# A change to a kernel

A Trainium2 kernel in Tile. Each change is traced through the code before it is run; then its result is given, and at the end why.

## The inputs

From the reference program:

~~~python
D_MODEL = 2048
BATCH = 1
SEQ = 512
DEPTH = 1
CHUNK = 64
MEM_TOKENS = 256
NORM_EPS = 1e-6
GDN_HEAD_DIM = 128
GDN_WIDTH = D_MODEL // 2
GDN_HEADS = GDN_WIDTH // GDN_HEAD_DIM
GDN_CONV = 4
GDN_COLS = 4 * GDN_WIDTH + 2 * GDN_HEADS
RWKV_HEAD_DIM = 64
RWKV_WIDTH = D_MODEL - GDN_WIDTH
RWKV_HEADS = RWKV_WIDTH // RWKV_HEAD_DIM
RWKV_DECAY_RANK = 64
RWKV_AAA_RANK = 64
RWKV_GATE_RANK = 160
RWKV_GN_EPS = 64e-5
RWKV_COLS = 3 * RWKV_WIDTH + RWKV_DECAY_RANK + RWKV_AAA_RANK + RWKV_GATE_RANK
IN_PROJ_COLS = GDN_COLS + RWKV_COLS
XA_HEADS = 4
XA_HEAD_DIM = D_MODEL // XA_HEADS
D_FF = 4 * D_MODEL
kernel_name = "hybrid_gdn_rwkv7_xattn_block"
~~~

The reference program's inputs, by name, type and shape:

~~~text
x: float32 [1, 512, 2048]
mem: float32 [1, 256, 2048]
norm_mix: float32 [1, 2048]
w_in: float32 [1, 2048, 7472]
gdn_conv_w: float32 [1, 4, 3072]
gdn_A_log: float32 [1, 8]
gdn_dt_bias: float32 [1, 8]
gdn_norm_w: float32 [1, 128]
rwkv_mu: float32 [1, 3360]
rwkv_w0: float32 [1, 1024]
rwkv_w2: float32 [1, 64, 1024]
rwkv_a0: float32 [1, 1024]
rwkv_a2: float32 [1, 64, 1024]
rwkv_g2: float32 [1, 160, 1024]
rwkv_k_k: float32 [1, 1024]
rwkv_k_a: float32 [1, 1024]
rwkv_r_k: float32 [1, 16, 64]
rwkv_ln_w: float32 [1, 1024]
rwkv_ln_b: float32 [1, 1024]
w_out: float32 [1, 2048, 2048]
norm_xattn: float32 [1, 2048]
norm_mem: float32 [1, 2048]
xattn_wq: float32 [1, 2048, 2048]
xattn_wk: float32 [1, 2048, 2048]
xattn_wv: float32 [1, 2048, 2048]
xattn_wo: float32 [1, 2048, 2048]
norm_mlp: float32 [1, 2048]
mlp_w_up: float32 [1, 2048, 8192]
mlp_w_down: float32 [1, 8192, 2048]
norm_final: float32 [2048]
~~~

## The kernel

This version passes the check below. Parts that the changes do not touch are left out, as marked.

~~~python
import math
from contextlib import ExitStack
import numpy as np
import concourse.bass as bass
import concourse.tile as tile
from concourse import mybir
F32 = mybir.dt.float32
F32R = mybir.dt.float32r
AF = mybir.ActivationFunctionType
ALU = mybir.AluOpType
AX = mybir.AxisListType
PSUM = bass.MemoryType.PSUM
DRAM = bass.MemoryType.DRAM
P = 128
T = 512
M = 256
KD = 16
# ... lines 18 to 59 left out
def build(tc, I, out):
    nc = tc.nc
    V, S, GP, PE = nc.vector, nc.scalar, nc.gpsimd, nc.tensor
    es = ExitStack()
    pc = es.enter_context(tc.tile_pool(name="pc", bufs=1))
    pd = es.enter_context(tc.tile_pool(name="pd", bufs=1, space=DRAM))
    ps = es.enter_context(tc.tile_pool(name="ps", bufs=1, space=PSUM))
    pw = es.enter_context(tc.tile_pool(name="pw", bufs=1))
    pa = es.enter_context(tc.tile_pool(name="pa", bufs=1))
    pq_cm = tc.tile_pool(name="pq", bufs=1)
    pq = pq_cm.__enter__()
    prm = pc.tile([P, NPRM], F32, name="prm")
    nc.sync.dma_start(prm, I["prm"])
    NC0 = 256
    cst0 = pc.tile([P, NC0], F32, name="cst0")
    cst = pq.tile([P, NCST - NC0], F32, name="cst")
    def K(name):
        o, w = CST[name]
        return cst0[:, o:o + w] if o < NC0 else cst[:, o - NC0:o - NC0 + w]
    def col(name, i=0):
        o, w = PRM[name]
        return prm[:, o + i:o + i + 1]
    def cols(name):
        o, w = PRM[name]
        return prm[:, o:o + w]
    ident, ones = K("ident"), K("ones")
    def cbias(v, nm):
        t = pc.tile([P, 1], F32, name=f"cb_{nm}")
        V.memset(t, float(v))
        return t
    b_eps6 = cbias(1e-6, "e6")
    b_gn = cbias(64e-5, "gn")
    b_one = cbias(1.0, "one")
# ... lines 93 to 100 stand in the diff
    def split(src, hi, lo, gain=None):
        if gain is None:
            S.copy(hi, src)
            V.tensor_tensor(out=lo, in0=src, in1=hi.bitcast(F32), op=ALU.subtract)
        else:
            S.activation(hi, src, AF.Copy, scale=gain)
            V.scalar_tensor_tensor(out=lo, in0=src, scalar=gain, in1=hi.bitcast(F32),
                                   op0=ALU.mult, op1=ALU.subtract)
    NWR, NWS, NY = 3, 2, 4
    wcnt, scnt = [0], [0]
    def wraw():
        wcnt[0] += 1
        return tile_of(pw, [P, 1024], F32, "wraw", f"wraw{wcnt[0]}", NWR)
    def wsplit():
        scnt[0] += 1
        return (tile_of(pw, [P, 1024], F32R, "whi", f"whi_{scnt[0]}", NWS),
                tile_of(pw, [P, 1024], F32R, "wlo", f"wlo_{scnt[0]}", NWS))
    def wload(src):
        raw = wraw()
        nc.sync.dma_start(raw if len(src.shape) == 2 else raw.rearrange("p (a b) -> p a b", b=P), src)
        hi, lo = wsplit()
        split(raw, hi, lo)
        return hi, lo
    def gemm(pt, wsrc, nk, hi, lo):
        for h in range(nk // 8):
            wh, wl = wload(wsrc[:, h * 1024:(h + 1) * 1024] if nk > 8 else wsrc)
            for kk in range(8):
                k = h * 8 + kk
                sl = slice(kk * P, (kk + 1) * P)
                mm(pt, wh[:, sl], hi[k], start=(k == 0), stop=False)
                mm(pt, wh[:, sl], lo[k], start=False, stop=False)
                mm(pt, wl[:, sl], hi[k], start=False, stop=(k == nk - 1))
    clock = dict.fromkeys(("PE", "DVE", "ACT", "POOL", "SP"), 0.0)
# ... lines 134 to 136 left out
    def tile_of(pool, shape, dt, tag, nm, bufs):
        t = pool.tile(shape, dt, tag=tag, name=nm, bufs=bufs)
# ... lines 139 to 147 left out
    class Lane:
        def __init__(self, eng, key, wait=0.0, margin=0.0):
            self.eng, self.key, self.slack = eng, key, (wait, margin)
        def __getattr__(self, nm):
            def op(*a, **k):
                aps = [x for x in list(a) + [k[n] for n in sorted(k) if n != "out"] if isinstance(x, bass.AP)]
                out = k["out"] if "out" in k else aps.pop(0)
                return self.key, nm, getattr(self.eng, nm), a, k, out, aps, self.slack
            return op
    SL, SM = Lane(nc.sync, "SP", wait=6000.0), Lane(nc.sync, "SP", margin=2500.0)
    DV, AC, GS, TE, SY = (Lane(e, k) for e, k in ((V, "DVE"), (S, "ACT"), (GP, "POOL"), (PE, "PE"), (nc.sync, "SP")))
    def cost(op):
        eng, nm, _, a, k, out, ins, _ = op
        n = out.free_size()
        if eng == "PE":
            l = ins[0]
            if l.dtype == F32R:
                return n * 0.417 + (13.3 if state["shape"] is None else 120.0)
            sh = (l.partition_size(), l.free_size())
            sw = 0 if state["shape"] == sh or sh == (128, 128) else 100
            if nm == "transpose":
                return sw + (110 if sh[0] > 64 else 40)
            if sh == (64, 64):
                return sw + (32 if op[5].tensor.name[:2] in ("ri", "gi", "pa", "pv", "pu", "pw", "pk", "po", "pp") else 59)
# ... lines 172 to 174 left out
        if eng == "DVE":
            if nm == "memset":
                return 60 + 0.3 * n
            if nm == "tensor_scalar":
                return 210 + 0.45 * n
            if nm == "tensor_tensor_scan":
                return 90 + 2.2 * n
            return 190 + 1.05 * n if nm == "scalar_tensor_tensor" else 154 + 1.05 * n
# ... lines 183 to 186 left out
        if eng == "POOL":
            return 116 + 0.75 * n if nm == "memset" else 235 + 2.3 * n
        return 100.0
    def start(op):
        eng, out = op[0], where(op[5])
        t = clock[eng]
        for b, log in [(where(i), landed) for i in op[6]] + [(out, landed), (out, seen)]:
            x, by = log.get(b, (0.0, eng))
            if eng == "SP" and by == "DMA" and b == out and log is landed:
# ... lines 196 to 198 left out
    def issue(op):
        eng, nm, f, a, k, out, ins, slack = op
# ... lines 201 to 211 left out
        if eng == "PE":
# ... lines 213 to 222 left out
    def chain(gen, rank, done=None):
        chains.append([gen, rank, done, None, None])
    def after(*ev):
        return lambda: ev in events
    def run():
        while chains:
            best = None
            for c in list(chains):
                while c[3] is None:
                    if c[4] is not None:
# ... lines 233 to 237 left out
                    except StopIteration:
                        chains.remove(c)
                        if c[2] is not None:
# ... lines 241 to 244 left out
                    else:
                        c[3] = r if isinstance(r, list) else [r]
                if c[3] is None:
                    continue
                t = max(start(o) for o in c[3])
                key = (t + (0 if c[3][0][0] == "PE" else 150 * c[1]), c[1])
                if best is None or key < best[0]:
                    best = (key, c)
            if best is None:
                assert not chains or any(c[4] is None or c[4]() for c in chains), "stuck"
# ... lines 255 to 259 left out
    def rsq_(o, x, scale, eps, bias=None):
        yield AC.activation(o, x, AF.Ln, bias=eps, scale=scale)
        if bias is None:
# ... lines 263 to 265 left out
    def split_(src, hi, lo, gain=None):
        if gain is None:
            yield AC.copy(hi, src)
            yield DV.tensor_tensor(out=lo, in0=src, in1=hi.bitcast(F32), op=ALU.subtract)
        else:
            yield AC.activation(hi, src, AF.Copy, scale=gain)
            yield DV.scalar_tensor_tensor(out=lo, in0=src, scalar=gain, in1=hi.bitcast(F32),
                                          op0=ALU.mult, op1=ALU.subtract)
    lock = []
    def sums_(pt, which, sq):
        yield lambda: not lock
        lock.append(pt)
        hi, lo = (tile_of(pm, [P, 512], F32R, t, f"{t}_{pt.tensor.name}", 1) for t in ("sumh", "suml"))
        yield from split_(sq, hi, lo)
        yield TE.matmul(pt, which, lo, start=True, stop=False)
        yield TE.matmul(pt, which, hi, start=False, stop=True)
        lock.pop()
    def act_tile(nm, dt=F32R):
        return tile_of(pa, [P, 512], dt, "act", nm, 32)
# ... lines 285 to 291 left out
    def tl(tag, w=512, bufs=1, shape=None):
        cnt[0] += 1
        return tile_of(pm, shape or [P, w], F32, tag, f"{tag}_{cnt[0]}", bufs)
# ... lines 295 to 299 left out
    mem4 = [I["memT"][:, k4 * 4:k4 * 4 + 4, :] for k4 in range(4)]
    NSQ = (50, 51, 52, 53)
    wq = [("w", I["w_in"][n][:, h * 1024:(h + 1) * 1024]) for h in range(2) for n in range(2)]
    for n in range(2, NIN):
        wq += [("s", mem4[j]) for j in range(4) if n == NSQ[j]]
        wq += [("w", I["w_in"][n][:, h * 1024:(h + 1) * 1024]) for h in range(2)]
    kpo = [(0, 0), (1, 0), (0, 1), (1, 1)] + [(n, h) for n in range(2, KD) for h in range(2)]
    hk = [("w", I["wk"][n][:, h * 1024:(h + 1) * 1024]) for n, h in kpo]
    wq += [("m", m) for m in mem4[:3]] + hk[:1] + [("m", mem4[3])] + hk[1:]
    wq += [("w", I["wqT"][n][:, g * 1024:(g + 1) * 1024]) for n in range(KD) for g in range(2)]
    NKP, NKQ = 2 * NIN, 2 * NIN + 2 * KD
    raws, halves, used, whole, piece = {}, {}, set(), set(), {}
# ... lines 312 to 320 left out
    def loader():
        w = nm = 0
        for i, (kind, _) in enumerate(wq):
            yield lambda: i in raws
            if kind == "w":
                if w in (2, 3):
                    hi, lo = (tile_of(pm, [P, 1024], F32R, t, f"w{t}", 1) for t in ("BK", "AR", "GA", "GB")[2 * w - 4:2 * w - 2])
                else:
                    prev = w - 4 if w in (4, 5) else w - NWS
                    if prev >= 0:
                        yield lambda: prev in used
# ... lines 332 to 340 left out
            else:
                yield from (memory if kind == "m" else squares)(nm % 4, raws[i])
                nm += 1
# ... lines 344 to 347 left out
    def consts():
        yield lambda: len(xr) == KD
        yield SY.dma_start(cst0, I["cst"][:, 0:NC0])
        yield SY.dma_start(cst, I["cst"][:, NC0:])
# ... lines 352 to 360 left out
    def half(i):
# ... lines 362 to 366 left out
    def xload(k):
        xr[k] = tl(("gq", "gk", "gv", "gz", "gkn", "gqn", "gEs", "gEG", "gqd", "gAq", "gkt", "tA", "E2", "k", "kp", "Kt")[k])
        return SY.dma_start(xr[k], I["xT"][:, k, :])
    def xin():
        for k in range(KD):
            hi, lo = act_tile(f"xhi{k}"), act_tile(f"xlo{k}")
            yield from split_(xr[k], hi, lo, col("norm_mix", k))
            xhi.append(hi)
            xlo.append(lo)
            if k + XA < KD:
                yield xload(k + XA)
    def xsum():
        yield AC.activation(rstd[:, 0:1], b_one, AF.Ln)
        for k in range(KD):
            yield lambda: len(xhi) > k
            if k == 0:
                yield AC.activation(acc, xr[k], AF.Square)
            else:
                sq = short()
                yield AC.activation(sq, xr[k], AF.Square)
                yield DV.tensor_tensor(out=acc, in0=acc, in1=sq, op=ALU.add)
        yield after("consts")
        pt = psb("pss", "scr", 1)
        yield TE.matmul(pt, ones, acc, start=True, stop=True)
# ... lines 391 to 415 left out
    def gemm_(pts, his, los, first, nk=KD, left=None):
        w = len(pts)
        for h in range(nk // 8):
            for j in range(w):
                yield half(first + h * w + j)
            for kk in range(8):
                k = h * 8 + kk
                sl = slice(kk * P, (kk + 1) * P)
# ... lines 424 to 436 left out
    def projections():
# ... lines 438 to 451 left out
            pt = psb(f"py{n}", "mm", 2)
# ... lines 453 to 456 left out
        for i, (n, h) in enumerate(kpo):
            if h == 0:
                yield after("kp", n - 2) if n >= 2 else after("py", NIN - 1)
                kpt[n] = psb(f"kp{n}", "mm", 2)
# ... lines 461 to 463 left out
            for k in range(8 * h, 8 * h + 8):
                yield lambda: len(mhl) > k
                sl = slice(k % 8 * P, k % 8 * P + P)
# ... lines 467 to 475 left out
        for i in range(2 * KD):
# ... lines 477 to 480 left out
            pts = [psb(f"kq{n}_{g}_{hh}", ("mm", "mg")[hh], 2) for hh in range(2)]
            for hh, pt in enumerate(pts):
                for d in range(4):
                    k = g * 8 + hh * 4 + d
                    sl = slice((hh * 4 + d) * P, (hh * 4 + d + 1) * P)
# ... lines 486 to 507 left out
        for hh, pt in enumerate(pts):
# ... lines 509 to 573 left out
        pt = psb("prt", "scg", 1)
# ... lines 575 to 580 left out
    TAU = [0] * 4 + [1] * 4
# ... lines 582 to 607 left out
    def inverse_blocks(nm, store, m, tags, temps, ready, out, moved=False):
# ... lines 609 to 612 left out
        s1, s2 = temps()
# ... lines 614 to 626 left out
        Ud = D
# ... lines 628 to 644 left out
    def inverse_levels(nm, Tm, Tt, N3, tags, big):
# ... lines 646 to 650 left out
        for l in range(2):
            mk = K("lv64")[:, l * 64:(l + 1) * 64].unsqueeze(1).broadcast_to([P, 2, 64])
            xt = tl(tags[0])
            X = v(xt)
            px = [psb(f"{nm}x{l}", "mg"), psb(f"{nm}w{l}", "mg")]
# ... lines 656 to 659 left out
            A, B = psb(f"{nm}u{l}", "mg"), psb(f"{nm}t{l}", "mg")
# ... lines 661 to 672 left out
        for f, pt in ((0, A), (2, B)):
            yield DV.tensor_tensor(out=Tm[hA, f:f + 2], in0=Tm[hA, f:f + 2], in1=v(pt)[hA, 0:2], op=ALU.add)
        for f, pt, x in ((0, A, Tt[hB, 0:2]), (2, B, big[hB, 2:4, 64:128])):
# ... lines 676 to 682 left out
        for f, pt, x in ((0, A, Tt[hA, 0:2]), (2, B, big[hA, 2:4, 0:64])):
# ... lines 684 to 687 left out
    def rwkv(j):
# ... lines 689 to 713 left out
        yield AC.activation(sq, k_, AF.Square, scale=col("kk", j))
# ... lines 715 to 768 left out
        CS = [slice(c * 64, (c + 1) * 64) for c in range(8)]
# ... lines 770 to 783 left out
        pat = [psb(f"pat{j}"), psb(f"pau{j}", "scr", 1)]
# ... lines 785 to 794 left out
        pak, pkv = [psb(f"pak{j}"), psb(f"pal{j}", "scr", 1)], psb(f"pkv{j}")
# ... lines 796 to 811 left out
        for l in range(2):
            X = c3(tl("k"))
# ... lines 814 to 819 left out
            p2 = psb(f"ri{j}u{l}")
            up = [prod(h ^ TAU[c], h ^ TAU[c], p2[:, CS[c]], X[:, c, :], Tt[:, c, :]) for h, c in L4 + H4]
            if l == 0:
                p1 = [psb(f"ri{j}s{l}", "scr", 1), psb(f"ri{j}t{l}")]
# ... lines 824 to 833 left out
        SWAP = ((slice(0, P), slice(0, P), slice(0, 256)), (hA, hB, slice(256, 512)), (hB, hA, slice(256, 512)))
        for o, i, c in SWAP:
            yield AC.copy(ov[i if c.start else o, c], pov[o, c])
        pq_ = [psb(f"pu{j}"), psb(f"pwt{j}")]
# ... lines 838 to 841 left out
        for h in (0, 1):
            for f in (0, 1):
                c = slice(f * 4 or 1, f * 4 + 4)
                yield AC.copy(WTz[HALF[h], c.start - 1:c.stop - 1, h * 64:h * 64 + 64],
# ... lines 846 to 851 left out
        yield AC.copy(lgs[0:96, 0:2 * P], lg[0:96, :])
        yield AC.copy(lgs[96:128, 0:P], lg[96:128, 0:P])
        yield DV.tensor_tensor(out=lgs[:, 2 * P:3 * P], in0=lg[:, 0:P], in1=lgs[:, 0:P].bitcast(F32), op=ALU.subtract)
        yield DV.tensor_tensor(out=lgs[64:96, P:2 * P], in0=lg[64:96, P:2 * P], in1=lgs[64:96, P:2 * P].bitcast(F32),
                               op=ALU.subtract)
        for c in range(7):
            if c > 0:
                p1 = psb(f"rs1_{j}_{c}", "scr", 1)
                yield TE.matmul(p1[:, 0:64], WTz[:, c - 1, :], Qs[:, CS[c]], start=True, stop=True)
                yield DV.tensor_tensor(out=U[:, CS[c]], in0=p1[:, 0:64], in1=U[:, CS[c]], op=ALU.add)
            p3 = psb(f"rs3_{j}_{c}", "scr", 1)
# ... lines 863 to 866 left out
            yield TE.matmul(p3[:, 0:64], BTz[:, c, :], U[:, CS[c]], start=True, stop=True)
            yield DV.scalar_tensor_tensor(out=Qs[:, nx], in0=p3[:, 0:64], scalar=lm, in1=Qs[:, nx],
                                          op0=ALU.mult, op1=ALU.add)
        p1 = psb(f"rs1_{j}_7", "scr", 1)
        yield TE.matmul(p1[:, 0:64], WTz[:, 6, :], Qs[:, CS[7]], start=True, stop=True)
        yield DV.tensor_tensor(out=U[:, CS[7]], in0=p1[:, 0:64], in1=U[:, CS[7]], op=ALU.add)
        if j < 7:
            yield after("front", j + 1)
        pos = [psb(f"po{j}", "scr", 1), psb(f"pp{j}")]
# ... lines 876 to 887 left out
        yield AC.activation(sq, cen, AF.Square)
        pvr = psb(f"pvr{j}", "scr", 1)
        yield from sums_(pvr, bonesr, sq)
        yield from rsq_(sq, pvr, 1.0 / 64, b_gn)
        pg = psb(f"pgt{j}", "scr", 1)
# ... lines 893 to 901 left out
    def gdn(h):
# ... lines 903 to 905 left out
        def conv(i, s, tag):
# ... lines 907 to 914 left out
            yfree.append(ys.pop(base + i))
# ... lines 916 to 919 left out
        def normed(x, bias, tag, nm):
            sq = gsh()
            yield AC.activation(sq, x, AF.Square)
            pn = psb(f"gn{h}_{nm}", "mg")
# ... lines 924 to 938 left out
        for c in range(4):
            cs = slice(c * P, (c + 1) * P)
            yield DV.scalar_tensor_tensor(out=E[:, cs], in0=E[:, cs], scalar=RT[:, c, 0, h:h + 1],
                                          in1=K("mbias"), op0=ALU.subtract, op1=ALU.min)
# ... lines 943 to 948 left out
        pkk = psb(f"pkk{h}", "mg")
        for c in range(4):
            cs = slice(c * P, (c + 1) * P)
# ... lines 952 to 965 left out
        pqk = psb(f"pqk{h}", "mg")
        for c in range(4):
            cs = slice(c * P, (c + 1) * P)
# ... lines 969 to 971 left out
        pkt = psb(f"pkt{h}", "mg")
        for c in range(4):
            cs = slice(c * P, (c + 1) * P)
# ... lines 975 to 979 left out
        pvt = psb(f"pvt{h}", "mg")
        for c in range(4):
            cs = slice(c * P, (c + 1) * P)
# ... lines 983 to 991 left out
        yfree.append(ys.pop(base + 3))
# ... lines 993 to 997 left out
        for c in range(4):
            cs = slice(c * P, (c + 1) * P)
            r1 = vb[:, cs]
            if c > 0:
                p1 = psb(f"gs1_{h}_{c}", "scg", 1)
                yield TE.matmul(p1[:, 0:P], wd[:, cs], Ss[:, cs], start=True, stop=True)
                r1 = short(P, "sg")
                yield DV.tensor_tensor(out=r1, in0=vb[:, cs], in1=p1[:, 0:P], op=ALU.subtract)
            p2 = psb(f"gs2_{h}_{c}", "scg", 1)
            yield TE.matmul(p2[:, 0:P], TtG[:, c, :], r1, start=True, stop=True)
            yield DV.tensor_copy(vns[:, cs], p2[:, 0:P])
            if c == 3:
                break
            p3 = psb(f"gs3_{h}_{c}", "scg", 1)
            yield TE.matmul(p3[:, 0:P], kt[:, cs], vns[:, cs], start=True, stop=True)
            nx = slice((c + 1) * P, (c + 2) * P)
            if c == 0:
                yield DV.tensor_copy(Ss[:, nx], p3[:, 0:P])
            else:
                yield DV.scalar_tensor_tensor(out=Ss[:, nx], in0=Ss[:, cs], scalar=eg[:, c:c + 1], in1=p3[:, 0:P],
                                              op0=ALU.mult, op1=ALU.add)
        po = psb(f"gpo{h}", "scg", 1)
        for c in range(4):
            cs = slice(c * P, (c + 1) * P)
# ... lines 1022 to 1025 left out
        yield AC.copy(o, po)
        sq = gsh()
        yield AC.activation(sq, o, AF.Square)
# ... lines 1029 to 1039 left out
    def squares(k4, raw):
        if k4 == 0:
            yield lambda: bool(yfree)
            macc.append(yfree.pop())
        mc = ybuf[macc[0]][:, 0:512]
        yield AC.activation(raw, raw, AF.Square)
        a, b = raw[:, 0:512], raw[:, 512:1024]
# ... lines 1047 to 1053 left out
    def memory(k4, raw):
        for i in range(4):
# ... lines 1056 to 1058 left out
            yield from split_(raw[:, i * M:(i + 1) * M], t[:, 0:M], t[:, M:2 * M], col("norm_mem", k))
            mhl.append(t)
    def memnorm(pt, mw):
# ... lines 1062 to 1064 left out
        yield AC.copy(mrs, mw)
# ... lines 1066 to 1093 left out
    hp = [ph.tile([P, 2, T], F32, tag=f"h{i}", name=f"h{i}", bufs=1) for i in range(8)]
    hres = [hp[k // 4 * 2 + k % 2][:, k // 2 % 2] for k in range(16)]
    def btile(nm, dt=F32R):
        return ph.tile([P, 512], dt, tag="actb", name=nm, bufs=24)
    def sl2(w=512):
        cnt[0] += 1
        return ph.tile([P, 512], F32, tag="sl", name=f"sl{cnt[0]}", bufs=3)[:, 0:w]
    pz_cm = tc.tile_pool(name="pz", bufs=1, reuse_waits="tile")
    pz = pz_cm.__enter__()
    HA, HB = slice(0, M), slice(M, 2 * M)
    comb = [[None] * 8 for _ in range(7)]
    B11, T1, T2, T3, T4, B22, B21 = range(7)
    def put(i, k, src):
        t = comb[i][k]
        S.copy(t[:, HA], src)
        V.tensor_tensor(out=t[:, HB], in0=src, in1=t[:, HA].bitcast(F32), op=ALU.subtract)
    def sub(o, a, b):
        V.tensor_tensor(out=o, in0=a, in1=b, op=ALU.subtract)
    def place(i, k, e, o):
        differ(i, e, o)
        put(i, k, block(i, e, o))
    def differ(i, e, o):
        if i == T1:
            sub(e[:, HA], e[:, HB], e[:, HA])
        elif i == T2:
            sub(e[:, HA], o[:, HB], e[:, HA])
# ... lines 1120 to 1129 stand in the diff
            r = p_.tile([P, 1024], F32, tag=tag, name=f"{tag}_{cnt[0]}", bufs=bufs)[:, 0:w] \
                if p_ is pw else p_.tile([P, pool[1]], F32, tag=tag, name=f"{tag}_{cnt[0]}", bufs=bufs)[:, 0:w]
# ... lines 1132 to 1168 stand in the diff
            a21 = wraw2(1)
# ... lines 1170 to 1214 stand in the diff
        o = t[:, 512:1024] if k < 6 else rstd if k == 7 else ph.tile([P, T], F32, tag="acc", name="mxo6", bufs=1)
        pair[k] = t[:, 0:512], o
        for j in range(2):
            nc.sync.dma_start(pair[k][j], mixd[2 * k + j])
    def spread(*which):
        for i, k in which:
            comb[i][k] = (btile if k < 3 or i == B21 and k < 6 else act_tile)(f"ob{i}_{k}")
            place(i, k, *pair[k])
    order = tc.manual_schedule(engines={nc.vector.engine, nc.scalar.engine})
    order.__enter__()
    vhl = []
    vsteps = [("v", n, h) for n in range(KD) for h in range(2)] + \
             [("o", h * 4 + g, q) for h in range(4) for g in range(4) for q in range(2)]
    banks, wts = {}, {}
    def weights(s):
        kind, n, h = vsteps[s]
        src = I["wv"][n] if kind == "v" else I["wo"][n % 4, n // 4]
        wts[s] = wload(src[:, h * 1024:(h + 1) * 1024])
    def vmultiply(s):
        kind, n, h = vsteps[s]
        wh, wl = wts.pop(s)
        if kind == "v":
            if h == 0:
                banks[n] = psb(f"vp{n}", "mm", 2)
            pt = banks[n]
            for k in range(h * 8, h * 8 + 8):
                sl = slice(k % 8 * P, k % 8 * P + P)
                if k == 0:
                    mm(pt, wh[:, sl], mhl[k], start=True, stop=False)
                mm(pt[:, 0:M], wl[:, sl], mhl[k][:, 0:M], start=False, stop=False)
                if k > 0:
                    mm(pt, wh[:, sl], mhl[k], start=False, stop=k == KD - 1)
            return
        if h == 0:
            banks[n] = [psb(f"vo{n}_{mt}", ("mg", "mm")[n % 2]) for mt in range(2)]
        for mt in range(2):
            for e in range(2):
                d = h * 2 + e
                sl = slice(e * 512, e * 512 + 512)
                hi, lo = vhl[n // 4 * 4 + d]
                vh, vl = hi[:, mt * P:(mt + 1) * P], lo[:, mt * P:(mt + 1) * P]
                mm(banks[n][mt], vh, wh[:, sl], start=(d == 0), stop=False)
                mm(banks[n][mt], vh, wl[:, sl], start=False, stop=False)
                mm(banks[n][mt], vl, wh[:, sl], start=False, stop=(d == 3))
    def leave(s):
# ... lines 1260 to 1262 left out
        if kind == "v":
            pt = banks.pop(n)
# ... lines 1265 to 1267 left out
            u, t = rstd[:, M:2 * M], sl2(M)
            S.copy(u, pt[:, M:2 * M])
            V.tensor_tensor(out=t, in0=pt[:, 0:M], in1=u, op=ALU.add)
            V.tensor_tensor(out=t, in0=t, in1=mrs, op=ALU.mult)
            parts[n] = t
            return
        for mt, pt in enumerate(banks.pop(n)):
            ev = sl2()
            S.copy(ev, pt)
# ... lines 1277 to 1279 left out
    made_at = {6 + 8 * k + x: [(i, k)] for k in range(3)
               for x, i in enumerate((B11, T1, B22, T2, B21, T3, None, T4)) if i is not None}
    made_at.update({33: [(B11, 3), (B11, 4)], 35: [(T1, 3), (B11, 5)], 37: [(T1, 4), (B11, 6)], 38: [(T1, 5)],
                    39: [(T1, 6), (B11, 7)], 41: [(T2, 3), (B21, 3)], 42: [(T1, 7)], 43: [(T2, 4), (B21, 4)],
                    45: [(T2, 5), (B21, 5)], 46: [(T2, 6)], 47: [(T2, 7)], 49: [(T3, 3)], 50: [(T3, 4)],
                    51: [(T3, 5)], 52: [(T3, 6)], 53: [(T3, 7)], 54: [(T4, 3)], 55: [(T4, 4)], 57: [(T4, 5)],
                    58: [(T4, 6)], 59: [(T4, 7), (B22, 3)], 61: [(B22, 4), (B22, 5)]})
    weights(0)
    for s in range(64):
        items = [(i, k) for i, k in made_at.get(s, ())]
        for i, k in items:
            comb[i][k] = (btile if k < 3 or i == B21 and k < 6 else act_tile)(f"ob{i}_{k}")
# ... lines 1292 to 1296 left out
        if s > 1 and vsteps[s - 2][0] == "v" and vsteps[s - 2][2]:
            n = vsteps[s - 2][1]
            split(parts.pop(n), *vhl[n])
        if s in staged:
            stage(staged[s])
        srcs = [(comb[i][k], block(i, *pair[k])) for i, k in items]
        for t, x in srcs:
            S.copy(t[:, HA], x)
        for t, x in srcs:
            V.tensor_tensor(out=t[:, HB], in0=x, in1=t[:, HA].bitcast(F32), op=ALU.subtract)
        vmultiply(s)
    order.__exit__(None, None, None)
    leave(63)
    def finish(n, acc):
        if n == 0:
            S.activation(acc, hres[n], AF.Square)
        else:
            sq = sl2()
            S.activation(sq, hres[n], AF.Square)
            V.tensor_tensor(out=acc, in0=acc, in1=sq, op=ALU.add)
    hh_, hl_, sqsum = [], [], []
    def second(n):
        hi, lo = act_tile(f"hh{n}"), act_tile(f"hl{n}")
        split(hres[n], hi, lo, col("norm_xattn", n))
        hh_.append(hi)
        hl_.append(lo)
    for p in range(8):
        xs = [None, None]
# ... lines 1325 to 1353 stand in the diff
    def ctile(nm):
        return pl.tile([P, 512], F32R, tag="actc", name=nm, bufs=10)
    rcol = pc.tile([P, 4], F32, name="rcol")
    nrcol = pc.tile([P, 4], F32, name="nrcol")
    def norm():
        pcol = psb("pcol")
        for t in range(4):
            mm(pcol[:, t:t + 1], sqsum[0][:, t * P:(t + 1) * P], ones[:, 0:1])
        rsq(rcol, pcol[:, 0:4], 1.0 / 2048, b_eps6)
        V.tensor_scalar(out=rcol, in0=rcol, scalar1=512.0 ** -0.5, scalar2=None, op0=ALU.mult)
        V.tensor_scalar(out=nrcol, in0=rcol, scalar1=-1.0, scalar2=None, op0=ALU.mult)
    prob = [btile(f"pr{m}", F32) for m in range(16)]
    phi = [ctile(f"phi{m}") for m in range(8)]
    plo = [(ctile if m < 2 else btile)(f"plo{m}") for m in range(8)]
    begun = []
    def attend(pt, wh, wl, half):
        for kk in range(4 * half, 4 * half + 4):
            sl = slice(kk * P, (kk + 1) * P)
            mm(pt, wh[:, sl], phi[kk], start=kk == 0, stop=False)
            mm(pt, wh[:, sl], plo[kk], start=False, stop=False)
            mm(pt, wl[:, sl], phi[kk], start=False, stop=kk == 7)
    turn = []
    def softmax(t):
        g, pts, probs = turn[0]
        mx, nb, sm = (pl.tile([P, 2], F32, tag=f"{x}1", name=f"{x}{g}_{t}", bufs=4) for x in ("mx", "nb", "sm"))
        V.tensor_reduce(out=mx, in_=pts[t].rearrange("p (e m) -> p e m", m=M), axis=AX.X, op=ALU.max)
        V.tensor_scalar(out=nb, in0=mx, scalar1=nrcol[:, t:t + 1], scalar2=None, op0=ALU.mult)
        prs = [prob[g * 8 + t * 2 + e][:, 0:M] for e in range(2)]
        for e, pr in enumerate(prs):
            S.activation(pr, pts[t][:, e * M:(e + 1) * M], AF.Exp, bias=nb[:, e:e + 1], scale=rcol[:, t:t + 1],
                         accum_out=sm[:, e:e + 1])
        V.reciprocal(out=sm, in_=sm)
        for e, pr in enumerate(prs):
            V.tensor_scalar(out=pr, in0=pr, scalar1=sm[:, e:e + 1], scalar2=None, op0=ALU.mult)
        probs += prs
    def turned():
        g, _, probs = turn.pop(0)
        for e in range(2):
            for mt in range(2):
                pt = psb(f"ptr{g}_{e}_{mt}", "mm", 2)
                for t in range(4):
                    PE.transpose(pt[:, t * P:(t + 1) * P], probs[t * 2 + e][:, mt * P:(mt + 1) * P], ident)
                kk = (g * 2 + e) * 2 + mt
                S.copy(phi[kk], pt)
                V.tensor_tensor(out=plo[kk], in0=pt, in1=phi[kk].bitcast(F32), op=ALU.subtract)
    for g in range(2):
        banks = (("mm", 2), ("mg", 2), ("mg", 2), ("mm", 2)), (("scr", 1), ("scg", 1), ("mx", 2), ("mx", 2))
        pts = [psb(f"sc{g}_{t}", *banks[g][t]) for t in range(4)]
        for n2 in range(8):
            cnt[0] += 1
            raw = pw.tile([P, 1024], F32, tag="wraw", name=f"kqr{cnt[0]}", bufs=NWR)
            for i in range(2):
                nc.sync.dma_start(raw[:, i * 512:(i + 1) * 512], KQd[2 * n2 + i][:, g * 512:(g + 1) * 512])
            wh = pw.tile([P, 1024], F32R, tag="whi", name=f"kqh{cnt[0]}", bufs=NWS)
            wl = pw.tile([P, 1024], F32R, tag="wlo", name=f"kql{cnt[0]}", bufs=NWS)
            split(raw, wh, wl)
# ... lines 1410 to 1427 left out
        if g == 1:
            for n in range(2):
                begun.append((psb(f"at{n}", "mg"), *wload(VOd[0][:, :, n * P:(n + 1) * P])))
                attend(*begun[n], 0)
        turn.append((g, pts, []))
# ... lines 1433 to 1436 left out
    def alloc(ks):
        for i in range(7):
            for k in ks:
                made[0] += 1
                comb[i][k] = (act_tile if made[0] <= 32 else btile)(f"cb{i}_{k}")
# ... lines 1442 to 1444 left out
    for n in range(KD):
# ... lines 1446 to 1449 left out
            pt = psb(f"at{n}", "mm", 2)
            gemm(pt, VOd[n // 4][:, :, (n % 4) * P:(n % 4 + 1) * P], 8, phi, plo)
        V.tensor_tensor(out=hres[n], in0=hres[n], in1=pt, op=ALU.add)
        if n == KD - 1:
            alloc([7])
        g = sl2()
        S.activation(g, hres[n], AF.Copy, scale=col("norm_mlp", n))
        if n % 2 == 0:
            ge = g
        if n % 2 == 0 and n < KD - 2:
            for i in (B11, T1):
                place(i, n // 2, ge, None)
        elif n % 2 == 1:
            for i in range(2, 7) if n < KD - 2 else (B11, B21, T1, T2, T4, T3, B22):
                place(i, n // 2, ge, g)
        finish(n, acc)
    pl_cm.__exit__(None, None, None)
    Ud = [pd.tile([P, 2, 512], F32, name=f"ud{i}", tag=f"ud{i}") for i in range(32)]
    pu_cm = tc.tile_pool(name="pu", bufs=1, reuse_waits="tile")
    pu = pu_cm.__enter__()
    uhl = [], []
    def usplit(f):
        if f >= 8:
            r = sl2()
        elif f % 2:
            r = ph.tile([P, T], F32, tag="acc", name=f"ur{f}", bufs=1)
        else:
            r = pu.tile([P, T], F32, tag="ur", name=f"ur{f}", bufs=1)
        nc.sync.dma_start(r, Ud[f // 2][:, f % 2, :])
        if f >= 8:
            V.tensor_tensor(out=r, in0=r, in1=rstd, op=ALU.mult)
        hi, lo = act_tile(f"uh{f}"), act_tile(f"ul{f}")
        if f < 56:
            split(r, hi, lo)
        else:
            for t, half in ((hi, HA), (lo, HB)):
                split(r[:, half], t[:, HA], t[:, HB])
        uhl[0].append(hi)
# ... lines 1488 to 1499 stand in the diff
                mm(pt, ones, acc)
                V.tensor_scalar(out=rstd, in0=pt, scalar1=1.0 / 2048, scalar2=1e-6, op0=ALU.mult, op1=ALU.add)
            if 3 < p < 8 and i == T1:
                c = slice((p - 4) * P, (p - 3) * P)
                V.reciprocal(out=rstd[:, c], in_=rstd[:, c])
            if 7 < p < 16 and i in (B11, T3):
                f = p - 8
                if i == B11:
                    ahead.append(pu.tile([P, T], F32, tag="ur", name=f"ua{f}", bufs=1))
                    nc.sync.dma_start(ahead[f], Ud[f // 2][:, f % 2, :])
                else:
                    V.tensor_tensor(out=ahead[f], in0=ahead[f], in1=rstd, op=ALU.mult)
                    nc.scalar.dma_start(Ud[f // 2][:, f % 2, :], ahead[f])
# ... lines 1513 to 1520 stand in the diff
        if k % 2:
            cnt[0] += 1
            t = pu.tile([P, 1024], F32, tag="wraw2", name=f"de{cnt[0]}", bufs=3)
            a, b = t[:, 0:T], t[:, T:2 * T]
        else:
            a = pu.tile([P, T], F32, tag="ur", name=f"de{f}", bufs=1)
            b = ph.tile([P, T], F32, tag="acc", name=f"do{f}", bufs=1)
        for j, r in enumerate((a, b)):
            nc.sync.dma_start(r, Ud[f // 2][:, j, :])
        yield
        for j, r in enumerate((a, b)):
            V.tensor_tensor(out=r, in0=r, in1=rstd, op=ALU.mult)
            hi, lo = act_tile(f"uh{f + j}"), act_tile(f"ul{f + j}")
            split(r, hi, lo)
            for half, t in zip(uhl, (hi, lo)):
                half += [None] * (f + j + 1 - len(half))
                half[f + j] = t
            yield
        for i, src, x, y in ((T1, HA, a[:, HB], a[:, HA]), (T2, HA, b[:, HB], a[:, HA]),
                             (T3, HB, b[:, HB], a[:, HB]), (T4, HA, b[:, HA], a[:, HA])):
            sub(a[:, src], x, y)
            t = btile(f"dt{i}_{f}")
            split(a[:, src], t[:, HA], t[:, HB])
            dcomb[e][i].append(t)
            yield
    def dblock(e, i, k):
        if i in dcomb[e]:
            return dcomb[e][i][k][:, HA], dcomb[e][i][k][:, HB]
        f = e * 8 + 2 * k + (i != B11)
        c = HB if i == B22 else HA
        return uhl[0][f][:, c], uhl[1][f][:, c]
    def downunit(e, g, aside):
        def raw(i):
            cnt[0] += 1
            r = wraw() if i in (0, 3) else pu.tile([P, 1024], F32, tag="wraw2", name=f"dr{cnt[0]}", bufs=3)
            nc.sync.dma_start(r, I["w_dm"][e - 1, g // 2, i])
            return r
        def ws():
            cnt[0] += 1
            return pu.tile([P, 1024], F32, tag="ws", name=f"dws{cnt[0]}", bufs=2)
        def product(i, a, tag):
            hi, lo = wsplit()
            split(a, hi, lo)
            pt = psb(f"d{e}_{g}_{i}", tag, 2)
            for q in range(2):
                o = pt[:, q * M:q * M + M]
                for k in range(4):
                    sl = slice(q * 512 + k * P, q * 512 + k * P + P)
                    bh, bl = dblock(e, i, k)
                    mm(o, hi[:, sl], bh, start=q + k == 0, stop=False)
                    mm(o, hi[:, sl], bl, start=False, stop=False)
                    mm(o, lo[:, sl], bh, start=False, stop=q == 1 and k == 3)
            next(aside, None)
            return pt
        two = lambda a: a.rearrange("p (q t) -> p q t", t=M)
        def add(m, half, src):
            h = hp[2 * g + m][:, :, half]
            V.tensor_tensor(out=h, in0=h, in1=two(src), op=ALU.add)
        def summed(a, b):
            o = sl2()
            V.tensor_tensor(out=o, in0=a, in1=b, op=ALU.add)
            return o
        a11, a12, a21, a22 = raw(0), raw(3), raw(1), raw(2)
        p1 = product(B11, a11, "mm")
        s1, s2 = ws(), ws()
        V.tensor_tensor(out=s1, in0=a21, in1=a22, op=ALU.add)
        p2 = product(B21, a12, "mg")
        sub(s2, s1, a11)
        u1 = sl2()
        S.copy(u1, p1)
        add(0, HA, p1)
        p6 = product(T2, s2, "mx")
        sub(a21, a11, a21)
        add(0, HA, p2)
        p5 = product(T1, s1, "mm")
        u2 = summed(u1, p6)
        add(0, HB, u2)
        sub(a12, a12, s2)
        p7 = product(T3, a21, "mg")
        add(0, HB, p5)
        add(1, HB, p5)
        p3 = product(B22, a12, "mx")
        u3 = summed(u2, p7)
        add(1, HA, u3)
        add(1, HB, u3)
        p4 = product(T4, a22, "mm")
        add(0, HB, p3)
        add(1, HA, p4)
    def aside(e, g):
# ... lines 1610 to 1615 left out
        elif g % 2:
            both = [downpair(e + 1, g - 1), downpair(e + 1, g)]
            while both:
                for x in list(both):
                    if next(x, both) is both:
                        both.remove(x)
                yield
    for e in range(7):
        uh, ul = uhl[0][e * 8:], uhl[1][e * 8:]
        for g in range(4):
# ... lines 1626 to 1628 left out
            else:
                for n in range(4 * g, 4 * g + 4):
                    pt = psb(f"dn{e}_{n}", "mm", 2)
                    gemm(pt, I["w_dn"][e, n], 8, uh, ul)
                    V.tensor_tensor(out=hres[n], in0=hres[n], in1=pt, op=ALU.add)
                    for _ in range(2):
                        next(beside, None)
            for _ in beside:
# ... lines 1637 to 1640 left out
    where_ = [(n, half) for half in (HA, HB) for n in range(KD)]
    wts, outs, sqs, ready = {}, {}, {}, []
    NGP = 5
    def multiply(s):
        n, half = where_[s]
        outs[s] = pt = psb(f"dn7_{s}", "mm", 2)
        wh, wl = wts[s]
        u = uhl[half is HB][56:]
        for k in range(8):
            sl = slice(k * P, k * P + P)
            if s < 31:
                mm(pt, wh[:, sl], u[k], start=k == 0, stop=False)
            else:
                mm(pt[:, HA], wh[:, sl], u[k][:, HA], start=k == 0, stop=False)
                mm(pt[:, HA], wh[:, sl], u[k][:, HB], start=False, stop=False)
            mm(pt[:, HA], wl[:, sl], u[k][:, HA], start=False, stop=k == 7)
    def collect(s):
        n, half = where_[s]
        h = hres[n][:, half]
        for part in ((HA, HB) if s < 31 else (HA,)):
            V.tensor_tensor(out=h, in0=h, in1=outs[s][:, part], op=ALU.add)
    def squared(s):
        n, half = where_[s]
        sqs[s] = sq = acc[:, half] if n == 0 else sl2(M)
        S.activation(sq, hres[n][:, half], AF.Square)
    def summed(s):
        n, half = where_[s]
        if 0 < n < KD - 1:
            V.tensor_tensor(out=acc[:, half], in0=acc[:, half], in1=sqs[s], op=ALU.add)
    def total(half, sq):
        pt = psb("pss3")[:, HA]
        mm(pt, ones, acc[:, half], start=True, stop=False)
        mm(pt, ones, sq, start=False, stop=True)
        return pt
    def scaled(n, half):
        h = hres[n][:, half]
        V.scalar_tensor_tensor(out=h, in0=h, scalar=col("norm_final", n), in1=rstd[:, half],
                               op0=ALU.mult, op1=ALU.mult)
        (nc.sync if n % 2 or half is HA else nc.scalar).dma_start(out[n][:, half], h)
    wts[0] = wload(I["w_dn"][7, 0])
    for s in range(32):
        if s:
            collect(s - 1)
        if s < 31:
            wts[s + 1] = wload(I["w_dn"][7, where_[s + 1][0]])
# ... lines 1686 to 1689 left out
        if s == 17:
            S.activation(rstd[:, HA], total(HA, sqs[15]), AF.Ln, bias=b_eps6, scale=1.0 / 2048)
        elif s == 18:
            S.activation(rstd[:, HA], rstd[:, HA], AF.Exp, scale=-0.5)
            ready += range(KD)
        elif s == 22:
            S.activation(rcol[:, 0:1], rstd[:, 0:1], AF.Sqrt)
        elif 24 <= s < 24 + NGP:
            S.activation(hres[s - 24][:, HB], hres[s - 24][:, HB], AF.Copy, scale=col("norm_final", s - 24))
        for _ in range((s > 18) + (18 < s < 24)):
            if ready:
                scaled(ready.pop(0), HA)
    collect(31)
    squared(31)
    pt = psb("pss4")
    for b in range(2):
        c = slice(M + b * P, M + b * P + P)
        mm(pt[:, b:b + 1], acc[:, c], ones[:, 0:1], start=True, stop=False)
        mm(pt[:, b:b + 1], sqs[31][:, b * P:b * P + P], ones[:, 0:1], start=False, stop=True)
    S.activation(rcol[:, 0:2], pt[:, 0:2], AF.Sqrt, bias=b_eps6, scale=1.0 / 2048)
    V.reciprocal(out=rcol[:, 0:2], in_=rcol[:, 0:2])
    row = psb("row")
    diag = sl2(M)
    V.tensor_scalar(out=diag[:, 0:P], in0=ident, scalar1=rcol[:, 0:1], scalar2=None, op0=ALU.mult)
    S.activation(diag[:, P:M], ident, AF.Copy, scale=rcol[:, 1:2])
    mm(row[:, HA], ones, diag)
    S.copy(rstd[:, HB], row[:, HA])
    done = sorted([(7 * i, i) for i in range(NGP)] + [(4 * (i - NGP), i) for i in range(NGP, KD)])
    for i, (_, n) in enumerate(done):
        h = hres[n][:, HB]
        if n < NGP:
            GP.tensor_tensor(out=h, in0=h, in1=rstd[:, HB], op=ALU.mult)
        else:
            V.scalar_tensor_tensor(out=h, in0=h, scalar=col("norm_final", n), in1=row[:, HA],
                                   op0=ALU.mult, op1=ALU.mult)
        (nc.scalar if i % 2 else nc.sync).dma_start(out[n][:, HB], h)
# ... lines 1726 to 1728 left out
def layout(inputs):
    a = {k: np.asarray(v) for k, v in inputs.items()}
    f = np.float32
    D = 2048
# ... lines 1733 to 1747 left out
    for j in range(8):
        s = slice(j * P, (j + 1) * P)
# ... lines 1750 to 1753 left out
    def put(name, arr, rows=slice(0, P)):
# ... lines 1755 to 1776 left out
    put("dtb", a["gdn_dt_bias"][0].reshape(8, 1), slice(32, 40))
    put("alog", a["gdn_A_log"][0].reshape(8, 1), slice(32, 40))
# ... lines 1779 to 1795 left out
    d["w_up"] = blocks7(a["mlp_w_up"][0])
# ... lines 1797 to 1816 left out
~~~

## The check

Each version is built for the chip and then run in the instruction-level simulator with its race detector on. The run must end, and the outputs must be finite and agree with the reference within bounds. A version can fail by a data race, a semaphore race, a deadlock, NaN or inf, wrong values, a read of memory that it has not written, or a refusal by the build. The simulator fills memory that was never written with NaN and refuses most reads of bytes that still belong to an earlier tile. Tile gives a tile its slot at its first write; tiles of one tag take their slots in the order in which the code first writes them, while other ready work may be reordered; a deadlock over slots is found when the kernel is built.

## Change 1, to the kernel above

~~~diff
--- before.py
+++ after.py
@@ -93,8 +93,8 @@
     b_lq = cbias(-0.5 * math.log(128.0), "lq")
     def psb(nm, tag="mx", bufs=2):
         return tile_of(ps, [P, 512], F32, tag, nm, bufs)
-    def mm(o, l, r, start=True, stop=True):
-        PE.matmul(o, l, r, start=start, stop=stop)
+    def mm(o, l, r, start=True, stop=True, again=False):
+        PE.matmul(o, l, r, start=start, stop=stop, skip_group_check=again)
     def rsq(o, x, scale, eps):
         S.activation(o, x, AF.Ln, bias=eps, scale=scale)
         S.activation(o, o, AF.Exp, scale=-0.5)
@@ -1120,10 +1120,11 @@
         elif i == T3:
             sub(e[:, HB], o[:, HB], e[:, HB])
         elif i == T4:
-            sub(e[:, HA], e[:, HA], o[:, HA])
+            sub(e[:, HA], o[:, HA], e[:, HA])
     def block(i, e, o):
         return o[:, HB] if i == B22 else o[:, HA] if i == B21 else e[:, HB] if i == T3 else e[:, HA]
-    def strassen(nm, pool, src, ks, done, used=None, first=False, wide=(), sums=None):
+    kept = []
+    def strassen(nm, pool, src, ks, done, used=None, first=False, sums=None):
         w = len(ks) * P
         def raw(p_, tag, bufs, i):
             cnt[0] += 1
@@ -1132,37 +1133,34 @@
             if i is not None:
                 nc.sync.dma_start(r, src[i])
             return r
-        def product(i, tag, a):
+        def product(i, a, pt, start=False):
             cnt[0] += 1
             hi = pw.tile([P, 1024], F32R, tag="whi", name=f"whi{cnt[0]}", bufs=NWS)[:, 0:w]
             lo = pw.tile([P, 1024], F32R, tag="wlo", name=f"wlo{cnt[0]}", bufs=NWS)[:, 0:w]
             split(a, hi, lo)
-            pt = psb(f"{nm}_{i}", tag)
-            pa_ = pt[:, HA]
             last = len(ks) - 1
             for zs in (range(last), range(last, last + 1)) if first else (range(last + 1),):
                 for z in zs:
-                    k, sl = ks[z], slice(z * P, z * P + P)
-                    if i in wide:
-                        mm(pt, hi[:, sl], comb[i][k], start=z == 0, stop=False)
-                    else:
-                        mm(pa_, hi[:, sl], comb[i][k][:, HA], start=z == 0, stop=False)
-                        mm(pa_, hi[:, sl], comb[i][k][:, HB], start=False, stop=False)
+                    mm(pt, hi[:, z * P:z * P + P], comb[i][ks[z]], start=start and z == 0, stop=False, again=True)
                 for z in zs:
-                    mm(pa_, lo[:, z * P:z * P + P], comb[i][ks[z]][:, HA], start=False, stop=z == last)
+                    mm(pt[:, HA], lo[:, z * P:z * P + P], comb[i][ks[z]][:, HA], start=False, stop=z == last, again=True)
             if used:
                 used(i)
-            return (pa_, pt[:, HB]) if i in wide else (pa_,)
-        def plus(o, a, p, op=ALU.add):
-            for x in p:
-                add(o, a, x, op)
-                a = o
-        def add(o, a, b, op=ALU.add):
+        def take(o, pt):
+            S.copy(o, pt[:, HB])
+            V.tensor_tensor(out=o, in0=pt[:, HA], in1=o, op=ALU.add)
+        def gain(o, pt):
+            for part in (HA, HB):
+                V.tensor_tensor(out=o, in0=o, in1=pt[:, part], op=ALU.add)
+        def combine(o, a, b, op=ALU.subtract):
+            o = o or raw(pool[0], "ws", 2, None)
             V.tensor_tensor(out=o, in0=a, in1=b, op=op)
+            return o
         def wraw2(i):
             return raw(pool[0], "wraw2", 3, i)
-        def ws():
-            return raw(pool[0], "ws", 2, None)
+        def tile2(j):
+            return sums[j] if sums else sl2()
+        x, y, z = (psb(f"{nm}_{t}", tag) for t, tag in (("x", "mx"), ("y", "mm"), ("z", "mg")))
         a11 = raw(pw, "wraw", NWR, 0)
         if first:
             a12, a22 = raw(pw, "wraw", NWR, 3), raw(pw, "wraw", NWR, 2)
@@ -1170,45 +1168,52 @@
         else:
             a21 = raw(pw, "wraw", NWR, 1)
             a22, a12 = wraw2(2), wraw2(3)
-        p1 = product(B11, "mx", a11)
-        c1 = sums[0] if sums else sl2()
-        c11, c12 = u1, u4 = c1[:, HA], c1[:, HB]
-        S.copy(u1, p1[0])
-        for x in p1[1:]:
-            add(u1, u1, x)
+        product(B11, a11, x, True)
         if first:
-            p2 = product(B21, "mg", a12)
-            p4 = product(T4, "mx", a22)
-        s1 = ws()
-        add(s1, a21, a22)
-        p5 = product(T1, "mg", s1)
-        s2 = ws()
-        add(s2, s1, a11, ALU.subtract)
-        p6 = product(T2, "mm", s2)
-        c2 = sums[1] if sums else sl2()
-        c21, c22 = u3, u2 = c2[:, HA], c2[:, HB]
-        plus(u2, u1, p6)
+            v = psb(f"{nm}_v", "scr", 1)
+            product(B21, a12, y, True)
+            product(T4, a22, v, True)
+        s1 = combine(None, a21, a22, ALU.add)
+        while kept:
+            kept.pop(0)()
+        c1 = tile2(0)
+        product(T1, s1, z, True)
+        take(c1[:, HA], x)
+        s2 = combine(None, s1, a11)
+        product(T2, s2, x)
+        c2 = tile2(1)
+        take(c2[:, HB], z)
         if first:
-            plus(c11, u1, p2)
-        plus(u4, u2, p5)
-        add(a21, a11, a21, ALU.subtract)
-        p7 = product(T3, "mm", a21)
-        plus(u3, u2, p7)
-        plus(c22, u3, p5)
-        done(1, HB, c2)
-        if not first:
-            p4 = product(T4, "mx", a22)
-        plus(c21, u3, p4, ALU.subtract)
-        done(1, HA, c2)
-        s4 = ws()
-        add(s4, a12, s2, ALU.subtract)
-        p3 = product(B22, "mg", s4)
-        plus(c12, u4, p3)
-        done(0, HB, c1)
-        if not first:
-            p2 = product(B21, "mm", a12)
-            plus(c11, u1, p2)
-        done(0, HA, c1)
+            gain(c1[:, HA], y)
+            s4 = combine(a12, a12, s2)
+            combine(a21, a11, a21)
+            product(B22, s4, z)
+            take(c1[:, HB], x)
+            product(T3, a21, x)
+            gain(c1[:, HB], z)
+            done(0, c1)
+            S.copy(c2[:, HA], v[:, HB])
+            V.tensor_tensor(out=c2[:, HA], in0=c2[:, HA], in1=v[:, HA], op=ALU.add)
+            def rest():
+                for half in (HA, HB):
+                    gain(c2[:, half], x)
+                done(1, c2)
+        else:
+            product(B21, a12, y, True)
+            combine(a21, a11, a21)
+            take(c1[:, HB], x)
+            product(T3, a21, x)
+            gain(c1[:, HA], y)
+            combine(a12, a12, s2)
+            product(B22, a12, z)
+            gain(c2[:, HB], x)
+            product(T4, a22, x)
+            gain(c1[:, HB], z)
+            done(0, c1)
+            def rest():
+                take(c2[:, HA], x)
+                done(1, c2)
+        kept.append(rest)
     pair = [None] * 8
     def stage(k):
         t = pz.tile([P, 1024], F32, tag="wraw2" if k < 6 else "ws", name=f"mx{k}", bufs=3 if k < 6 else 2)
@@ -1325,29 +1330,28 @@
         def used(i):
             if i == T1:
                 if p == 0:
-                    spread((B22, 6), (B22, 7))
+                    spread((B21, 6), (B21, 7))
                 for j in (1, 0):
                     xs[j] = sl2()
                     nc.sync.dma_start(xs[j], I["xT"][:, 2 * p + j, :])
             elif i == T2 and p == 0:
-                spread((B21, 6), (B21, 7))
+                spread((B22, 6), (B22, 7))
                 sqsum.append(ph.tile([P, T], F32, tag="acc", name="acc1", bufs=1))
             if p == 7 and i in (T2, T3):
                 for n in range(2) if i == T2 else range(2, 4):
                     second(n)
-        def gained(j, half, c):
-            if half is HB:
-                return
+        def gained(j, c, p=p, xs=xs):
             V.tensor_tensor(out=c, in0=c, in1=xs[j], op=ALU.add)
             acc = sqsum[0]
-            if p == 0 and j:
+            if p == 0 and not j:
                 S.activation(acc, c, AF.Square)
             else:
                 sq = sl2()
                 S.activation(sq, c, AF.Square)
                 V.tensor_tensor(out=acc, in0=acc, in1=sq, op=ALU.add)
         strassen(f"op{p}", (pz, 1024), [I["w_out"][p, i] for i in range(4)], list(range(8)), gained, used,
-                 wide=(B11, T2, T3) if 0 < p < 7 else (), sums=hres[2 * p:2 * p + 2])
+                 sums=hres[2 * p:2 * p + 2])
+    kept.pop()()
     pz_cm.__exit__(None, None, None)
     pl_cm = tc.tile_pool(name="pl", bufs=1, reuse_waits="tile")
     pl = pl_cm.__enter__()
@@ -1488,12 +1492,10 @@
         uhl[1].append(lo)
     ahead = []
     for p in range(32):
-        def square(i, half, c):
-            t = c[:, half]
-            S.activation(t, t, AF.Relu)
-            S.activation(t, t, AF.Square)
-            if half is HA:
-                nc.scalar.dma_start(Ud[p][:, i, :], c)
+        def square(i, c, p=p):
+            S.activation(c, c, AF.Relu)
+            S.activation(c, c, AF.Square)
+            nc.scalar.dma_start(Ud[p][:, i, :], c)
         def used(i):
             if p == 0 and i == B21:
                 pt = psb("pss2")
@@ -1513,8 +1515,8 @@
             if p == 31 and i in (T1, T2, T3):
                 for f in (range(0, 3), range(3, 6), range(6, 8))[i - T1]:
                     usplit(f)
-        strassen(f"up{p}", (pu, 1024), [I["w_up"][p, i] for i in range(4)], list(range(8)), square, used, p == 0,
-                 range(7) if 0 < p < 31 else ())
+        strassen(f"up{p}", (pu, 1024), [I["w_up"][p, i] for i in range(4)], list(range(8)), square, used, p == 0)
+    kept.pop()()
     dcomb = {e: {i: [] for i in (T1, T2, T3, T4)} for e in range(1, 7)}
     def downpair(e, k):
         f = e * 8 + 2 * k
~~~

### Trace

1. Hunks in order.
 - `mm` gains `again`, passed as `skip_group_check`; every matmul through `mm` carries it.
 - `differ` T4 flips sign: `sub(e[:, HA], o[:, HA], e[:, HA])`.
 - `strassen` head: `wide` goes, `kept` appears. `product` takes an operand and a bank; every product is 512 wide. New helpers are `take`, `gain`, `combine`, `tile2`. Banks are x ("mx"), y ("mm"), z ("mg").
 - `strassen` body: seven products accumulate into x, y, z (and v, "scr", when `first`). The c2 tail is deferred in `rest`.
 - Out projection: the B21 and B22 spreads swap, `gained` binds `p` and `xs`, and acc is seeded by j = 0. `kept.pop()()` precedes the exit of pz.
 - Up projection: `square` works on a whole [P,512] tile and binds `p`. `kept.pop()()` follows the loop.

2. Algebra, normal branch. x holds p1 after B11, then p1+p6 after T2, then p1+p6+p7 after T3, and T4 adds the new p4. z holds p5, then p5+p3. y holds p2.
 - c1[HA] = take x at p1, plus y: p1+p2.
 - c1[HB] = take x after T2, plus z after B22: p1+p6+p5+p3.
 - c2[HB] = take z at p5, plus x after T3: p5+p1+p6+p7.
 - c2[HA] = take x after T4: u3+p4.
 The removed lines gave c12 = u2+p5+p3, c22 = u3+p5, c21 = u3−p4 and c11 = p1+p2. These agree if p4 is negated.

3. Is each snapshot taken before the next accumulation? `take(c1[:, HA], x)` is emitted before `product(T2, s2, x)`. `take(c2[:, HB], z)` precedes `product(B22, ..., z)`. `take(c1[:, HB], x)` precedes `product(T3, a21, x)`. `gain(c2[:, HB], x)` precedes `product(T4, a22, x)`. Each is a read followed by a write of one tile, which Tile orders by semaphore. That also keeps PE off the bank while ACT or DVE reads it. ACT and DVE inside `take` are ordered by `o`.

4. First branch. v = p4 and y = p2. z = p5, copied to c2[HB], then z = p5+p3. c1[HB] takes x before T3. c2[HA] = v. `rest` adds x (u3) to both halves: p4+u3 and p5+u3. Correct.

5. T4's sign. By the time T4 is placed, e[HA] holds T2, so the new operand is B21−T2, the negative of the old. Who else consumes T4? `downunit` uses `dcomb`, built by its own `(T4, HA, b[:, HA], a[:, HA])`, with `add(1, HA, p4)`; it does not call `differ`. The placement of T4 in the `made_at` loop is in lines left out, but `differ` is the printed routine for it. An output aliasing in1 at identical addresses is elementwise and the old T1 line has the same form of overlap: source and destination coincide exactly, so no port reads an already overwritten neighbour.

6. Written bits. The first matmul of x has `start=True` at z = 0 and covers all 512 columns. The Trainium skill's PSUM page says such a matmul clears the bank's bits and overwrites; later ones without it add where bits are set. Both halves have bits set by that first matmul. The `lo` matmuls add on HA only. T2, T3 and T4 enter with `start=False`: they add onto kept data. VectorE and ScalarE only read. With `first`, z runs 0..6 then 7, and start still comes only at 0. Later groups reopen after a `stop`; that skill page says `last_mm` has no effect, and `again=True` turns off the group check by its name.

7. PSUM slots. x of p stays alive until `rest` runs in p+1, after `product(B11, a11, x, True)` there. Two mx slots: x(0) in one, x(1) in the other, and x(2) needs x(0), released in p = 1. Does `pss2` in the first up step take a third? The op tail was popped beforehand, so mx holds x(up0) and pss2. Then x(up1) needs pss2 released, and its reader `V.tensor_scalar(out=rstd...)` does not depend on up1. y and z have two slots each and are finished within their own p, except that nothing deferred reads them. v uses "scr" once. No cycle.

8. SBUF tag "sl", 3 slots, up phase. c1(0)=A, c2(0)=B, c1(1)=C, c2(1)=A after the store of c1(0), c1(2)=B after the store of c2(0). `while kept` runs before `c1 = tile2(0)`, so c2(0)'s store is emitted before the later claim. Last trip: p = 31 runs p = 30's tail, then `kept.pop()()` handles 31.

9. "sl" in the out phase. p: xs[1]=A, xs[0]=B, sq=C. In p+1 `rest` reads xs[1], then writes sq into A or B, both already read. Then `used(T1)` of p+1 takes two more, with earlier readers emitted. For p = 0, `gained(1)` takes its sq in p = 1. No slot waits on a later instruction.

10. Late binding. `rest` runs when the loop variable has advanced. Does `gained` then use the wrong xs? `p=p, xs=xs` are bound at definition, and `xs` is filled in place through `xs[j] = sl2()`. `square` binds `p=p`. `c2`, `x`, `done` are locals of the strassen call. Closes.

11. acc seeding. `done(0, c1)` of p = 0 is the first call, and `p == 0 and not j` writes acc by activation. The tile is made in `used(T2)`, before that. The earlier tenant `mxo6` is read by both spreads, at T1 (B21, 6) and T2 (B22, 6), both emitted before acc1's first write. Closes.

12. Spread order. The new order is B11, T1, T2, B21, T3, B22, T4. B21's 6 and 7 arrive at T1, B22's at T2: both before use. `act` slots: 28 from `made_at` plus 4, total 32, unchanged.

13. Operand reuse. `combine(a12, a12, s2)` overwrites a12 after `product(B21, a12, ...)` has split it, in both branches. `combine(a21, a11, a21)` follows s1's read of a21. ws holds only s1 and s2, two slots; s1 is last read by s2's combine. `o = o or raw(...)` sees None or an access pattern; its truth value for an access pattern is not printed, but nothing shows a raise.

14. p = 7 `second(0..3)` reads hres from p = 0, 1, whose tails ran by p = 2. Its act slots come from B11 and T1 tiles, used for the last time earlier. `usplit` at p = 31 reads Ud[0..3], stored long before; Ud[31] row 1 is stored by `kept.pop()()` before `downpair` is defined.

15. Engine rules: `gain` and `take` give VectorE one PSUM input each. The fp32 outputs go to SBUF. The wide F32R matmuls write 512 columns, one bank.

16. Weighed: no fault was reached. The riskiest access is the deferred read of x in `rest` while the next strassen runs. It is closed by the two mx slots and by `while kept` standing before the next `used(T1)` and c1. Residual doubt lies in the builder's acceptance of `skip_group_check` and `o or`. The forecast is that the version passes.

Verdict before the run: it passes the check (chance of passing: 86 in 100).

### Result

The version passed the check. It also gave the right result on a Trainium2 chip.

## Why change 1 passed

A near version read memory that it had not written, or went out of bounds:

~~~text
RuntimeError: Attempt to read data for sbuf tensor acc1_14134 (id: 1688) accessed memory that's potentially conflicting with
  - mxo6_13059 (line 1220, 
~~~

From that version to this one:

~~~diff
--- before.py
+++ after.py
@@ -1344,5 +1344,5 @@
             V.tensor_tensor(out=c, in0=c, in1=xs[j], op=ALU.add)
             acc = sqsum[0]
-            if p == 0 and j:
+            if p == 0 and not j:
                 S.activation(acc, c, AF.Square)
             else:
~~~

The change reverses the order in which a pair of rows finishes. The old code called `done(1, HB, c2)` and `done(1, HA, c2)` before `done(0, HA, c1)`. The new code calls `done(0, c1)` inside `strassen` and leaves `done(1, c2)` to `rest`, which runs in the next call. The first `gained` of p = 0 therefore has j = 0.

The easiest break was the running sum `acc`. It is made by `sqsum.append(ph.tile(... tag="acc", name="acc1", bufs=1))` without being written, and a tile takes its slot only at its first write. `if p == 0 and not j:` makes the first call write `acc` with `S.activation(acc, c, AF.Square)`; every later call adds to it.

The near version kept `if p == 0 and j:`. Its j = 0 call took the else branch and read `in0=acc` before any write. The message names `acc1_14134` and `mxo6_13059`. `mxo6` is the previous tenant of the same one-slot tag in `ph`, so the bytes still belonged to it. The rule that refuses the read comes from the check's description and the message. The old test was right in the passing kernel because row 1 finished first there.

The deferred tail is safe because `gained` binds `p=p, xs=xs`, and `while kept` drains the tail before `tile2(0)` and before `used(T1)` claims new slots.

The trace in hindsight. Step 11 decided it: it named the j = 0 seed, the T2 allocation and the `mxo6` tenant, which is the fault of the near version.

Step 13 is false in "ws holds only s1 and s2": `stage` also puts `mx6` and `mx7` under `ws` in `pz`, in the same two slots. The late spreads read the `o` parts, `mxo6` and `rstd`, so those tiles need no later read there.

Step 9 is false for p = 0 in "sq=C" and "writes sq into A or B": `gained(0)` takes no `sq` there, so the deferred one is the third claim, C.

Step 6 says without a limit that T4 enters with `start=False`. That holds for the normal branch; with `first` the call is `product(T4, a22, v, True)`, which opens its own bank.

Step 5 rested partly on left-out lines for T4's placement. The pass settles that doubt, and the doubts over `skip_group_check` and `o or raw(...)`.

To carry over. When a change reorders completion callbacks or defers one, find the callback that seeds an accumulator and check that the first call actually made takes the writing branch.
